# A change to a kernel

A Trainium2 kernel in Tile. Each change is traced through the code before it is run; then its result is given, and at the end why.

## The inputs

From the reference program:

~~~python
D_MODEL = 1024
BATCH = 1
SEQ = 512
DEPTH = 1
D_MIX = D_MODEL
D_CONF = D_MIX // 4
D_ATT = D_MIX // 4
D_SC = D_MIX // 4
D_POOL = D_MIX - D_CONF - D_ATT - D_SC
HEAD_DIM = 64
N_ATT_HEADS = D_ATT // HEAD_DIM
CONF_KERNEL = 31
SC_KERNEL = 3
POOL_WINDOWS = (2, 4, 8, 16)
N_POOL_GROUPS = len(POOL_WINDOWS)
POOL_GROUP_DIM = D_POOL // N_POOL_GROUPS
D_FF = 4 * D_MODEL
D_PLE = 256
Q_BLOCK = 128
EPS = 1e-6
SPLITS = (2 * D_CONF, D_ATT, D_ATT, D_ATT, N_ATT_HEADS, D_SC, D_SC, D_SC, D_POOL)
D_IN = sum(SPLITS)
SPLIT_IDX = tuple(int(s) for s in np.cumsum(SPLITS)[:-1])
HQ_A = 8
HKV_A = 2
DH_A = 64
WINDOW = 128
BLOCK_A = 128
H_B = 4
DK_B = 128
DV_B = 256
GK_RANK = 16
GATE_NORMALIZER = 16.0
CHUNK_B = 64
SUB_B = 16
D_FF_2 = 2816
CONV_W = 3
QA_W = HQ_A * DH_A
KVA_W = HKV_A * DH_A
QKB_W = H_B * DK_B
VB_W = H_B * DV_B
SPLITS_2 = (QA_W, KVA_W, KVA_W, QKB_W, QKB_W, VB_W, VB_W, GK_RANK, D_MODEL, D_MODEL)
_drawn_inputs = setup_inputs
def setup_inputs(seed=0):
    out = dict(first_inputs(seed))
    for name, value in second_inputs(seed + 1).items():
        if name != "x":
            out[name + "_2"] = value
    return out
def setup_inputs(seed=0):
    import zlib
    import numpy as np
    out = dict(_drawn_inputs(seed))
    spreads = {}
    factors = {'b_forget': 8.0,
     'conf_ln_g': 3.285,
     'conf_ln_b': 8.0,
     'pool_scale': 2.877,
     'g_ple_pre': 5.432,
     'ln_mix_g_2': 3.074,
     'q_norm_g_2': 8.0,
     'k_norm_g_2': 8.0,
     'sinks_2': 200.0,
     'b_gk_2': 7.726,
     'gla_norm_g_2': 7.176,
     'ln_ffn_g_2': 2.71,
     'conv_b_2': 8.0}
    for name, (base, spread) in spreads.items():
        noise = np.random.default_rng([zlib.crc32(name.encode()), seed]).standard_normal(out[name].shape)
        drawn = base * np.exp(spread * noise) if base else spread * noise
        out[name] = jnp.asarray(drawn.astype(out[name].dtype))
    for name, factor in factors.items():
        out[name] = (out[name] * factor).astype(out[name].dtype)
    return out
~~~

## The kernel

This version passes the check below. Parts that the changes do not touch are left out, as marked.

~~~python
import itertools
from contextlib import ExitStack
import numpy as np
import concourse.bacc as bacc
import concourse.bass as bass
import concourse.tile as tile
from concourse import mybir
from concourse.bass_utils import run_bass_kernel_spmd
F32 = mybir.dt.float32
F32R = mybir.dt.float32r
BF16 = mybir.dt.bfloat16
U8 = mybir.dt.uint8
I32 = mybir.dt.int32
AF = mybir.ActivationFunctionType
ALU = mybir.AluOpType
AX = mybir.AxisListType
P = 128
S = 512
D = 1024
KT = D // P
NB = S // P
EPS = 1e-6
NEG = -1.0e30
CONF_KERNEL = 31
POOL_WINDOWS = (2, 4, 8, 16)
D_FF = 4096
HT = D_FF // P
D_FF_2 = 2816
HT2 = D_FF_2 // P
HCUT = (0, 11, 22, 32)
LEVELS = (64, 32, 16, 8, 4, 2, 1)
Z1 = dict(conf_a=0, conf_b=256, q=512, k=768, v=1024, f=1280, sc_h=1284, sc_b=1540, sc_c=1796, pool=2052)
Z2 = dict(qa=0, ka=512, va=640, qb=768, kb=1280, vb=1792, rb=2816, gk=3840, ga=3856, gb=4880)
_PRM = [
# ... lines 35 to 40 left out
PRM = {}
# ... lines 42 to 45 left out
NPRM = _o
def _range(c, n=P):
    return tuple(range(c, c + n))
def weight_plan():
    plan = []
    def chunk(name, blocks, pool=False):
        plan.append((name, blocks, pool))
    def kouter(name, tiles, ks, per=2, pool=0):
        for n, i in enumerate(range(0, len(ks), per)):
            chunk(name, [(k, c) for k in ks[i : i + per] for c in tiles], pool and n % pool == pool - 1)
    def mtile(name, c, ks, per=8, pool=False):
        for i in range(0, len(ks), per):
            chunk(name, [(k, c) for k in ks[i : i + per]], pool)
# ... lines 59 to 75 left out
    def ple(i):
        chunk("p", [(k, _range(0, S)) for k in range(2)])
        chunk("w_ple_proj", [(k, _range(m * P)) for m in range(4 * i, 4 * i + 4) for k in range(2)])
# ... lines 79 to 93 left out
    def head(h):
        if h:
            chunk("w_in_2", [(k, _range(z["vb"] + 256 * h, 256)) for k in range(4)])
            chunk("w_in_2", [(k, _range(z["vb"] + 256 * h, 256)) for k in range(4, 8)])
        mtile("w_in_2", _range(z["qb"] + h * P), k8)
        mtile("w_in_2", _range(z["kb"] + h * P), k8)
    def gate(h):
        for m in (2 * h, 2 * h + 1):
            mtile("w_in_2", _range(z["rb"] + m * P), k8)
# ... lines 103 to 130 left out
PLAN = weight_plan()
CHUNK_COLS = [sum(len(c) for _, c in blocks) for _, blocks, _ in PLAN]
NWT = sum(CHUNK_COLS) * P
WMAX = max(CHUNK_COLS)
RAW_BUFS = 3
SPL_BUFS = 3
LOAD_AHEAD = 4
SPLIT_AHEAD = 2
class SumSq:
    def __init__(self, bd):
        self.bd, self.parts = bd, []
        self.a = None
    def add(self, src, scale=1.0, last=False, eng=None):
        bd = self.bd
        if self.a is None:
            self.a = bd.sp.tile([P, S], F32, tag="acc", name=bd.name("acc"), bufs=2)
            self.parts.append(self.a)
            bd.nc.scalar.activation(self.a, src, AF.Square, scale=scale)
            return
        q = bd.sp.tile([P, S], F32, tag="sq", name=bd.name("sq"), bufs=2)
        bd.nc.scalar.activation(q, src, AF.Square, scale=scale)
        if last:
            self.parts.append(q)
        else:
            (eng or bd.nc.vector).tensor_tensor(self.a, self.a, q, ALU.add)
class Builder:
    def __init__(self, tc, A, ctx):
        self.tc, self.nc, self.A, self.ctx = tc, tc.nc, A, ctx
        self.n = 0
        self.const = ctx.enter_context(tc.tile_pool(name="const", bufs=1))
        self.wp = ctx.enter_context(tc.tile_pool(name="wp", bufs=1))
        self.sp = ctx.enter_context(tc.tile_pool(name="sp", bufs=1))
        self.raws, self.spl = [], []
        self.wpos = 0
        self.clock, self.tasks = 0.0, []
    def name(self, s):
        self.n += 1
        return f"{s}_{self.n}"
    def load_consts(self):
        nc, A, c = self.nc, self.A, self.const
        def ld(n, shape, dt=F32):
            t = c.tile(shape, dt, name=n)
            nc.scalar.dma_start(t, A[n])
            return t
        warm = c.tile([P, 1], F32, name="warm0")
# ... lines 176 to 180 left out
        self.ones = c.tile([P, P], F32, name="ones")
        nc.vector.memset(self.ones, 1.0)
        self.eps = c.tile([P, 1], F32, name="eps")
        nc.vector.memset(self.eps, EPS)
    def load_more_consts(self):
        nc, A, c = self.nc, self.A, self.const
        def ld(n, shape, dt=F32):
            t = c.tile(shape, dt, name=n)
            nc.sync.dma_start(t, A[n])
            return t
        tmp = self.wp.tile([P, WMAX], F32, tag="raw", name="masks", bufs=RAW_BUFS)
        nc.sync.dma_start(tmp[:, :960], A["masks"])
        self.identb = c.tile([P, P], BF16, name="identb")
        nc.vector.tensor_copy(self.identb, self.ident)
        self.cmask = c.tile([P, P], BF16, name="cmask")
        nc.vector.tensor_copy(self.cmask, tmp[:, 0:128])
        self.smask = c.tile([P, 256], BF16, name="smask")
        nc.vector.tensor_copy(self.smask, tmp[:, 128:384])
        self.lmask = c.tile([P, 7 * 256 + 512], U8, name="lmask")
        for i, (o, w) in enumerate([(384 + 64 * i, 64) for i in range(7)] + [(832, 128)]):
            nc.vector.tensor_copy(
                self.lmask[:, i * 256 : i * 256 + NB * w].rearrange("p (c k) -> p c k", c=NB),
# ... lines 203 to 205 left out
        self.hconf = c.tile([P, 2 * CONF_KERNEL], F32, name="hconf")
        nc.vector.tensor_scalar(self.hconf, self.p("conf_dw"), 0.5, None, ALU.mult)
        self.hlg = c.tile([P, 2], F32, name="hlg")
        nc.vector.tensor_scalar(self.hlg, self.p("conf_ln_g"), 0.5, None, ALU.mult)
        self.hlb = c.tile([P, 2], F32, name="hlb")
        nc.vector.tensor_scalar(self.hlb, self.p("conf_ln_b"), 0.5, None, ALU.mult)
        self.hple = c.tile([P, 8], F32, name="hple")
        nc.vector.tensor_scalar(self.hple, self.p("g_ple_post"), 0.5, None, ALU.mult)
        self.gqk = c.tile([P, 1], F32, name="gqk")
        nc.vector.tensor_tensor(self.gqk, self.p("gq"), self.p("gk"), ALU.mult)
    def p(self, n, i=None, w=1):
        o, tot = PRM[n]
        if i is None:
            return self.prm[:, o : o + tot]
        return self.prm[:, o + i : o + i + w]
    def _dma(self, i):
        cols = CHUNK_COLS[i]
        off = sum(CHUNK_COLS[:i]) * P
        raw = self.wp.tile([P, WMAX], F32, tag="raw", name=f"raw{i}", bufs=RAW_BUFS)
        self.nc.sync.dma_start(
            raw[:, :cols], self.A["wst"][off : off + cols * P].rearrange("(p c) -> p c", p=P)
        )
        self.raws.append(raw)
    def _split(self, i):
        nc = self.nc
        cols = CHUNK_COLS[i]
        hi = self.wp.tile([P, WMAX], F32R, tag="whi", name=f"whi{i}", bufs=SPL_BUFS)
        lo = self.wp.tile([P, WMAX], F32R, tag="wlo", name=f"wlo{i}", bufs=SPL_BUFS)
        raw = self.raws[i]
        with self.tc.high_priority():
            nc.scalar.activation(hi[:, :cols], raw[:, :cols], AF.Copy)
            eng = nc.gpsimd if PLAN[i][2] else nc.vector
            eng.tensor_tensor(lo[:, :cols], raw[:, :cols], hi[:, :cols].bitcast(F32), ALU.subtract)
        self.spl.append((hi, lo))
    def prefetch(self):
        while len(self.raws) < min(len(PLAN), self.wpos + LOAD_AHEAD):
            self._dma(len(self.raws))
        while len(self.spl) < min(len(PLAN), self.wpos + SPLIT_AHEAD):
            self._split(len(self.spl))
    def nextw(self, ahead=True):
        i = self.wpos
        self.wpos += 1
        if ahead:
            self.prefetch()
        while len(self.raws) <= i:
            self._dma(len(self.raws))
        while len(self.spl) <= i:
            self._split(len(self.spl))
        hi, lo = self.spl[i]
        out, c = [], 0
        for _, cols in PLAN[i][1]:
            out.append((hi[:, c : c + len(cols)], lo[:, c : c + len(cols)]))
            c += len(cols)
        return out
    def spawn(self, delay, gen):
        task = [self.clock + delay, gen]
        self.tasks.append(task)
        return task
    def tick(self, us):
        self.clock += us
        for task in list(self.tasks):
            if task[0] <= self.clock:
                self._step(task)
    def _step(self, task):
        d = next(task[1], None)
        if d is None:
            self.tasks.remove(task)
        else:
            task[0] = self.clock + d
    def finish(self, task):
        while task in self.tasks:
            self._step(task)
    def mm3(self, ps, w, x, first, last, **kw):
        mm = self.nc.tensor.matmul
        (wh, wl), (xh, xl) = w, x
        mm(ps, wl, xh, start=first, stop=False, **kw)
        mm(ps, wh, xh, start=False, stop=False, **kw)
        mm(ps, wh, xl, start=False, stop=last, **kw)
    def mm3_tok(self, ps, x, w, first, last):
        mm = self.nc.tensor.matmul
        (wh, wl), (xh, xl) = w, x
        mm(ps, xh, wl, start=first, stop=False)
        mm(ps, xh, wh, start=False, stop=False)
        mm(ps, xl, wh, start=False, stop=last)
    def mm(self, *a, **k):
        self.nc.tensor.matmul(*a, **k)
    def kouter(self, nm, xs, ks=range(8), per=2):
        pss = [self.mmps() for _ in range(nm)]
        ks = list(ks)
        mm = self.nc.tensor.matmul
        for i in range(0, len(ks), per):
            w = self.nextw()
            for a, k in enumerate(ks[i : i + per]):
                first, last = i + a == 0, i + a == len(ks) - 1
                xh, xl = xs[k]
                for m in range(nm):
                    wh, wl = w[a * nm + m]
                    mm(pss[m], wl, xh, start=first, stop=False)
                    mm(pss[m], wh, xh, start=False, stop=False)
                self.tick(nm * 0.43)
                for m in range(nm):
                    wh, wl = w[a * nm + m]
                    mm(pss[m], wh, xl, start=False, stop=last)
                self.tick(nm * 0.215)
        return pss
    def mtile(self, xs, ks=range(8), per=8):
        ps = self.mmps()
        ks = list(ks)
        for i in range(0, len(ks), per):
            w = self.nextw()
            for a, k in enumerate(ks[i : i + per]):
                self.mm3(ps, w[a], xs[k], i + a == 0, i + a == len(ks) - 1)
                self.tick(0.645)
        return ps
    def split(self, src, hi, lo, scale=None):
        nc = self.nc
        h32 = hi.bitcast(F32)
        if scale is None:
            nc.scalar.activation(hi, src, AF.Copy)
            nc.vector.tensor_tensor(lo, src, h32, ALU.subtract)
        else:
            nc.scalar.activation(hi, src, AF.Copy if isinstance(scale, float) else AF.Identity, scale=scale)
            nc.vector.scalar_tensor_tensor(lo, src, scale, h32, ALU.mult, ALU.subtract)
    def rsqrt(self, r, src, scale):
        V = self.nc.vector
        w = src.shape[1]
        x, t = (self.sp.tile([P, w], F32, tag=f"nr{i}{w}", name=self.name("nr"), bufs=2) for i in "xt")
        V.tensor_scalar(x, src, scale, EPS, ALU.mult, ALU.add)
        V.tensor_scalar(r.bitcast(I32), x.bitcast(I32), -0.5, float(0x5F1FFFF9), ALU.mult, ALU.add)
        for c, d in ((-0.703952253, 0.703952253 * 2.38924456), (-0.50000016, 1.50000047)):
            V.tensor_tensor(t, r, r, ALU.mult)
            V.scalar_tensor_tensor(t, t, c, x, ALU.mult, ALU.mult)
            V.scalar_tensor_tensor(r, t, d, r, ALU.add, ALU.mult)
    def rstd_tok(self, parts, scale, sel=None, n=1, tag="rc", ptag="aux", sqrt=False):
        nc = self.nc
        sel = self.ones[:, :1] if sel is None else sel
        ps = self.aux("st", ptag)
        for i, a in enumerate(parts):
            for b in range(NB):
                self.mm(
                    ps[:, b * n : (b + 1) * n], a[:, b * P : (b + 1) * P], sel, start=(i == 0 and b == 0),
                    stop=(i == len(parts) - 1), skip_group_check=True,
                )
        r = self.sp.tile([P, NB * n], F32, tag=tag, name=self.name(tag), bufs=3)
        if sqrt:
            nc.scalar.activation(r, ps[:, : NB * n], AF.Sqrt, bias=self.eps, scale=scale)
            nc.vector.reciprocal(r, r)
        else:
            self.rsqrt(r, ps[:, : NB * n], scale)
        return r
    def bcast(self, r, ptag="aux"):
        nc = self.nc
        ps = self.aux("bc", ptag)
        dg = self.sp.tile([P, S], F32, tag="dg", name=self.name("dg"), bufs=1)
        idb = self.ident.rearrange("p (o k) -> p o k", o=1).to_broadcast([P, 2, P])
        for i in range(2):
            s = slice(i * 256, i * 256 + 256)
            rb = r[:, 2 * i : 2 * i + 2].rearrange("p (b o) -> p b o", o=1).to_broadcast([P, 2, P])
            nc.vector.tensor_tensor(dg[:, s].rearrange("p (b k) -> p b k", b=2), idb, rb, ALU.mult)
            self.mm(ps[:, s], self.ones, dg[:, s], start=True, stop=True)
        return ps
    def bcast_sb(self, r, ptag="aux"):
        ps = self.bcast(r, ptag)
        R = self.sp.tile([P, S], F32, tag="rst", name=self.name("R"), bufs=2)
        self.nc.scalar.activation(R, ps, AF.Copy)
        return R
    def rchain(self, sq, scale, ptag="aux", sqrt=False):
        self.rc = self.rstd_tok(sq.parts, scale, ptag=ptag, sqrt=sqrt)
        yield 1.2 if sqrt else 2.4
        self.R = self.bcast_sb(self.rc, ptag)
    def sumsq(self):
        return SumSq(self)
    def pair(self, pool, tag, bufs):
        hi = pool.tile([P, S], F32R, tag=tag + "h", name=self.name(tag + "h"), bufs=bufs)
        lo = pool.tile([P, S], F32R, tag=tag + "l", name=self.name(tag + "l"), bufs=bufs)
        return hi, lo
    def psum_phase(self, ctx, name, **tags):
        self.banks, self.cycle = {}, itertools.cycle(["mm"])
        for tag, bufs in tags.items():
            pool = self.tc.tile_pool(name=name + tag, bufs=bufs, space=bass.MemoryType.PSUM, reuse_waits="tile")
            self.banks[tag] = ctx.enter_context(pool)
    def aux(self, what, tag="aux"):
        return self.banks[tag].tile([P, S], F32, tag=tag, name=self.name(what))
    def mmps(self):
        return self.aux("mm", next(self.cycle))
    def post_norm(self, sq, mg, gpost, gpre, spill=None, fill=None):
        nc = self.nc
        sq2 = self.sumsq()
        xs = []
        V, SC = nc.vector, nc.scalar
        E = mybir.EngineType
        with self.tc.manual_schedule(engines={E.DVE, E.Activation, E.PE}):
            fill = fill() if fill else iter(())
            ev = [next(fill, None)]
            r = self.rstd_tok(sq.parts, 1.0 / D, ptag="sw", sqrt=True)
            ev.append(next(fill, None))
            R = self.bcast(r, "sw")
            ev += fill
            for m in range(8):
                if m < len(ev) and ev[m]:
                    ev[m]()
                V.scalar_tensor_tensor(mg[m], mg[m], gpost[:, m : m + 1], R, ALU.mult, ALU.mult)
                V.tensor_tensor(self.h[m], self.h[m], mg[m], ALU.add)
                hi, lo = self.pair(self.xp, "x", 8)
                xs.append((hi, lo))
                SC.activation(hi, self.h[m], AF.Identity, scale=self.p(gpre, m))
                if m:
                    self.lo_split(m - 1, xs, gpre)
                if spill is not None:
                    nc.sync.dma_start(spill[m], self.h[m])
            self.lo_split(7, xs, gpre)
        for m in range(8):
            sq2.add(self.h[m], eng=nc.gpsimd)
        return xs, sq2
    def lo_split(self, m, xs, gpre):
        hi, lo = xs[m]
        self.nc.vector.scalar_tensor_tensor(lo, self.h[m], self.p(gpre, m), hi.bitcast(F32), ALU.mult, ALU.subtract)
    def block1_mixer(self):
        nc, A = self.nc, self.A
        V, SC = nc.vector, nc.scalar
        hip = self.tc.high_priority
        with self.tc.tile_pool(name="m1", bufs=1) as pl, ExitStack() as ctx:
            self.psum_phase(ctx, "ps1", mm=4, lg=2, pt=1, aux=1)
            def t(tag, bufs, shape=None, dt=F32):
                return pl.tile(shape or [P, S], dt, tag=tag, name=self.name(tag), bufs=bufs)
            xs = []
            sq = self.sumsq()
            for k in range(8):
                hi, lo = self.pair(self.xp, "x", 8)
                self.split(self.h[k], hi, lo, self.p("g_mix_pre", k))
                xs.append((hi, lo))
            for k in range(8):
                sq.add(self.h[k], last=(k == 7))
            rc = self.rstd_tok(sq.parts, 1.0 / D)
            R = self.bcast_sb(rc)
            mix = [None] * 8
            pb0, pa0, pb1, pa1 = self.kouter(4, xs, per=1)
            conv = []
            for i, (pb, pa) in enumerate(((pb0, pa0), (pb1, pa1))):
                th, ga = t("s", 4), t("s", 4)
                up = t("pad", 4, [P, S + 32])
                nc.gpsimd.memset(up[:, :30], 0.0)
                with hip():
                    V.tensor_tensor(th, pb, R, ALU.mult)
                    V.tensor_tensor(ga, pa, R, ALU.mult)
                SC.activation(th, th, AF.Tanh, scale=0.5)
                V.scalar_tensor_tensor(up[:, 30 : 30 + S], th, 1.0, ga, ALU.add, ALU.mult)
                conv.append(up)
            self.load_more_consts()
            wpool = t("wpool", 1, [P, 256])
            nc.sync.dma_start(wpool, A["wpool"])
            one256 = t("one256", 1, [P, P])
            V.memset(one256, 1.0 / 256.0)
# ... lines 459 to 461 left out
            for b in range(NB):
                ps = self.mmps()[:, :260]
                for k in range(8):
                    xh, xl = xs[k]
                    self.mm3_tok(ps, (xh[:, b * P : b * P + P], xl[:, b * P : b * P + P]), w[k], k == 0, k == 7)
                with hip():
                    SC.activation(vtok[:, b, :], ps[:, :256], AF.Identity, scale=rc[:, b : b + 1])
                    V.scalar_tensor_tensor(
                        lf[:, b, :], ps[:, 256:260], rc[:, b : b + 1], self.p("b_forget", 0, 4), ALU.mult, ALU.add
# ... lines 471 to 475 left out
            lfp = t("lfp", 1, [P, NB, P])
            nc.gpsimd.memset(lfp, 0.0)
            V.scalar_tensor_tensor(lfp[:, :, 0:128:32], lf, 0.0, l1, ALU.min, ALU.subtract)
            psc = self.aux("psc")
# ... lines 480 to 545 left out
            for i in range(2):
# ... lines 547 to 574 left out
                self.mm(ps, wpool[:, i * P : (i + 1) * P], d, start=True, stop=True)
                mix[6 + i] = self.pair(pl, "mix", 4)
                self.split(ps, *mix[6 + i], self.p("pool_scale", i))
            us = []
# ... lines 579 to 586 left out
            for i in range(2):
                self.mm(pm, one256, us[i], start=(i == 0), stop=(i == 1))
            sq = self.sumsq()
            for i in range(2):
                V.tensor_tensor(us[i], us[i], pm, ALU.subtract)
                sq.add(us[i], last=(i == 1))
            Rc = self.bcast(self.rstd_tok(sq.parts, 1.0 / 256, ptag="lg"), "lg")
            ys = []
            for i in range(2):
                u = us[i]
                V.tensor_tensor(u, u, Rc, ALU.mult)
                th = t("s", 4)
                SC.activation(th, u, AF.Tanh, scale=self.hlg[:, i : i + 1], bias=self.hlb[:, i : i + 1])
                V.tensor_scalar(u, u, self.p("conf_ln_g", i), self.p("conf_ln_b", i), ALU.mult, ALU.add)
                V.scalar_tensor_tensor(th, th, 1.0, u, ALU.add, ALU.mult)
# ... lines 602 to 605 left out
            for m in range(2):
                ps = self.aux("pw", "lg")
                for k in range(2):
                    self.mm3(ps, w[2 * m + k], ys[k], k == 0, k == 1)
                mix[m] = self.pair(self.xp, "x", 8)
                self.split(ps, *mix[m])
            mg = [self.mgp.tile([P, S], F32, tag="mg", name=self.name("mg"), bufs=8) for _ in range(8)]
            sq = self.sumsq()
            def evac(m, ps):
                sq.add(ps, last=(m == 7))
                SC.activation(mg[m], ps, AF.Copy)
                if m == 4:
                    w = self.sp.tile([P, 1], F32, name="warm1")
                    SC.activation(w, mg[m][:, :1], AF.Sqrt, bias=self.eps, scale=0.0)
# ... lines 620 to 625 left out
    def block1_mlp(self, sq, mg, spill):
        nc, A = self.nc, self.A
        V, SC = nc.vector, nc.scalar
        hip = self.tc.high_priority
        with self.tc.tile_pool(name="f1", bufs=1, reuse_waits="tile") as pl, ExitStack() as ctx:
            self.cycle = itertools.cycle(["mm"] * 4 + ["gl"] * 2)
            ctx.enter_context(self.tc.manual_schedule(engines={mybir.EngineType.PE}))
            def t(tag, bufs, shape=None, dt=F32):
                return pl.tile(shape or [P, S], dt, tag=tag, name=self.name(tag), bufs=bufs)
            pe = []
            def ple_proj():
                p_ = self.nextw()
                w = self.nextw(False)
                for m in range(4):
                    ps = self.mmps()
                    for k in range(2):
                        self.mm3(ps, w[2 * m + k], p_[k], k == 0, k == 1)
                    e = t("pe", 8)
                    pe.append(e)
                    yield lambda e=e, ps=ps: SC.activation(e, ps, AF.Copy)
            xs, sq = self.post_norm(sq, mg, self.p("g_mix_post"), "g_mlp_pre", fill=ple_proj)
            mg = [self.mgp.tile([P, S], F32, tag="mg", name=self.name("mg"), bufs=8) for _ in range(8)]
            def up_evac(ps):
                a = t("s", 3)
                V.scalar_tensor_tensor(a, ps, 0.0, R, ALU.max, ALU.mult)
                SC.activation(a, a, AF.Square)
                pr = self.pair(pl, "hid", HCUT[1])
                self.split(a, *pr)
                return pr
            hid = {}
            rt = self.spawn(19.0, self.rchain(sq, 1.0 / D, "sw", True))
            pss = self.kouter(4, xs)
            pss.append(self.mtile(xs))
            self.finish(rt)
            R = self.R
            sq = self.sumsq()
            for i, ps in enumerate(pss):
                hid[i] = up_evac(ps)
            for c in range(len(HCUT) - 1):
# ... lines 665 to 668 left out
                for m in range(8):
                    ps = self.mtile(hid, ks, 6)
                    if c == 0:
                        SC.activation(mg[m], ps, AF.Copy)
                    else:
                        V.tensor_tensor(mg[m], mg[m], ps, ALU.add)
                    if c == len(HCUT) - 2:
                        sq.add(mg[m], last=(m == 7))
            xs, sq = self.post_norm(sq, mg, self.p("g_mlp_post"), "g_ple_pre", fill=ple_proj)
            rt = self.spawn(19.0, self.rchain(sq, 1.0 / D, "sw", True))
            pss = self.kouter(4, xs)
            pss.append(self.mtile(xs))
            self.finish(rt)
            R = self.R
            sq = self.sumsq()
            def gate_evac(m, ps):
                a = t("s", 3)
                V.tensor_tensor(a, ps, R, ALU.mult)
                SC.activation(a, a, AF.Tanh, scale=0.5)
                V.scalar_tensor_tensor(pe[m], a, 1.0, pe[m], ALU.add, ALU.mult)
                sq.add(pe[m], 0.5, eng=nc.gpsimd)
            for m, ps in enumerate(pss):
                gate_evac(m, ps)
            gate_evac(5, self.mtile(xs))
            st, bc = self.aux("st", "sw"), self.aux("bc", "sw")
            dg = self.sp.tile([P, S], F32, tag="dg", name=self.name("dg"), bufs=1)
            r = self.sp.tile([P, NB], F32, tag="rc", name=self.name("rc"), bufs=3)
            parts = sq.parts + [self.sp.tile([P, S], F32, tag="sq", name=self.name("sq"), bufs=2) for _ in range(2)]
            idb = self.ident.rearrange("p (o k) -> p o k", o=1).to_broadcast([P, 2, P])
            def sums(i, hf):
                for b in (2 * hf, 2 * hf + 1):
                    self.mm(
                        st[:, b : b + 1], parts[i][:, b * P : (b + 1) * P], self.ones[:, :1], start=(i == 0 and b == 0),
                        stop=(i == 2), skip_group_check=True,
                    )
            def first_sums():
                sums(0, 0)
                sums(0, 1)
                yield from ()
            def chain(hf):
                s = slice(256 * hf, 256 * hf + 256)
                sums(1, hf)
                sums(2, hf)
                rb = r[:, 2 * hf : 2 * hf + 2]
                self.rsqrt(rb, st[:, 2 * hf : 2 * hf + 2], 1.0 / D)
                V.tensor_tensor(
                    dg[:, s].rearrange("p (b k) -> p b k", b=2), idb,
                    rb.rearrange("p (b o) -> p b o", o=1).to_broadcast([P, 2, P]), ALU.mult,
                )
                yield 2.2
                self.mm(bc[:, s], self.ones, dg[:, s], start=True, stop=True)
            def norm(m, s):
                V.scalar_tensor_tensor(pe[m][:, s], pe[m][:, s], self.hple[:, m : m + 1], bc[:, s], ALU.mult, ALU.mult)
                V.tensor_tensor(self.h[m][:, s], self.h[m][:, s], pe[m][:, s], ALU.add)
                hi, lo = xs2[m]
                SC.activation(hi[:, s], self.h[m][:, s], AF.Identity, scale=self.p("ln_mix_g", m))
                V.scalar_tensor_tensor(
                    lo[:, s], self.h[m][:, s], self.p("ln_mix_g", m), hi[:, s].bitcast(F32), ALU.mult, ALU.subtract
                )
            halves = (slice(0, 256), slice(256, 512))
            self.spawn(6.0, first_sums())
            w = [self.nextw(), self.nextw()]
            last = [(m, self.mmps(), t("s", 3)) for m in (6, 7)]
            xs2 = [self.pair(self.xp, "x", 8) for _ in range(8)]
            order = ctx.enter_context(ExitStack())
            order.enter_context(self.tc.manual_schedule(engines={mybir.EngineType.DVE}))
            for hf, s in enumerate(halves):
                for m, ps, a in last:
                    for k in range(8):
                        self.mm3(ps[:, s], w[m - 6][k], [x[:, s] for x in xs[k]], k == 0, k == 7)
                        self.tick(0.323)
                    if hf and m == 7:
                        self.finish(first)
                        norm(0, halves[0])
                    V.tensor_tensor(a[:, s], ps[:, s], R[:, s], ALU.mult)
                    SC.activation(a[:, s], a[:, s], AF.Tanh, scale=0.5)
                    V.scalar_tensor_tensor(pe[m][:, s], a[:, s], 1.0, pe[m][:, s], ALU.add, ALU.mult)
                    SC.activation(parts[m - 5][:, s], pe[m][:, s], AF.Square, scale=0.5)
                task = self.spawn(2.0, chain(hf))
                if hf == 0:
                    first = task
            xs = xs2
            for m in range(1, 4):
                norm(m, halves[0])
            zqp = [self.mmps() for _ in range(4)]
            w = self.nextw() + self.nextw()
            for s in halves:
                if s is halves[1]:
                    self.finish(task)
                    for m in range(4):
                        norm(m, s)
                    for m in range(4, 8):
                        norm(m, slice(0, S))
                    order.close()
                    sq = self.sumsq()
                    for m in range(8):
                        sq.add(self.h[m], eng=nc.gpsimd)
                        nc.sync.dma_start(spill[m], self.h[m])
                for k in range(4):
                    for m in range(4):
                        self.mm3(
                            zqp[m][:, s], w[4 * k + m], [x[:, s] for x in xs[k]], k == 0 and s is halves[0], False,
                            skip_group_check=True,
                        )
                    self.tick(1.29)
            for k in (4, 6):
                w = self.nextw()
                for a in range(2):
                    for m in range(4):
                        self.mm3(zqp[m], w[4 * a + m], xs[k + a], False, k + a == 7, skip_group_check=True)
            return xs, sq, zqp
    def block2_mixer(self, xs, sq, zqp, spill):
        nc, A = self.nc, self.A
        V, SC = nc.vector, nc.scalar
        hp = self.tc.high_priority
        with ExitStack() as ctx:
            pl = ctx.enter_context(self.tc.tile_pool(name="m2", bufs=1, reuse_waits="tile"))
            self.cycle = itertools.cycle(["mm"])
            gctx = ctx.enter_context(ExitStack())
            gl = gctx.enter_context(self.tc.tile_pool(name="m2g", bufs=1, reuse_waits="tile"))
            def t(tag, dt=F32):
                return (pl if tag in "wy" else gl).tile([P, S], dt, tag=tag, name=self.name(tag), bufs=BUFS2[tag])
            def g_(tag, bufs, shape, dt=F32):
                return gl.tile(shape, dt, tag=tag, name=self.name(tag), bufs=bufs)
            def tok_group(dst, n, per):
                pss = [self.mmps()[:, :n] for _ in range(NB)]
                for i in range(0, 8, per):
                    w = self.nextw()
                    for a in range(per):
                        k = i + a
                        xh, xl = xs[k]
                        for b in range(NB):
                            s = slice(b * P, (b + 1) * P)
                            self.mm3_tok(pss[b], (xh[:, s], xl[:, s]), w[a], k == 0, k == 7)
                with hp():
                    for b in range(NB):
                        SC.activation(dst[:, b, :], pss[b], AF.Identity, scale=rc[:, b : b + 1])
            zq, zk = [t("w") for _ in range(4)], t("w")
            rc = self.rstd_tok(sq.parts, 1.0 / D, ptag="gl")
            R = self.bcast_sb(rc, "gl")
            vt = g_("vt", 1, [P, NB, 400])
            tok_group(vt, 400, 2)
            pg = self.aux("pg", "gl")
            for b in range(NB):
# ... lines 813 to 816 left out
            for x in kts:
                nc.gpsimd.memset(x, 0.0)
            pr_ = self.aux("pr_", "sw")
            for j in range(4):
                with hp():
                    V.tensor_tensor(zq[j], zqp[j], R, ALU.mult)
                sq = t("w")
                SC.activation(sq, zq[j], AF.Square)
                for n in range(NB):
                    c = n * 8 + j * 2
                    self.mm(pr_[:, c : c + 2], sq[:, n * P : (n + 1) * P], self.bsel, start=True, stop=True)
            ps = self.mtile(xs)
            with hp():
                V.tensor_tensor(zk, ps, R, ALU.mult)
            sq = t("w")
            SC.activation(sq, zk, AF.Square)
            rq = self.sp.tile([P, 32], F32, tag="rq", name="rq", bufs=1)
            self.rsqrt(rq, pr_[:, :32], 1.0 / 64)
            V.tensor_scalar(rq, rq, 0.125, None, ALU.mult)
            rk = self.rstd_tok([sq], 1.0 / 64, self.bsel, 2, "rk", "sw")
            dg = self.sp.tile([P, S], F32, tag="dg", name=self.name("dg"), bufs=1)
            pk = self.aux("pk", "sw")
            for b in range(NB):
                s = slice(b * P, (b + 1) * P)
                for g in range(2):
                    V.tensor_scalar(dg[:, g * 256 : g * 256 + P], self.ident, rk[:, 2 * b + g : 2 * b + g + 1], None, ALU.mult)
                    self.mm(pk[64 * g : 64 * g + 64, s], self.ones[:, :64], dg[:, g * 256 : g * 256 + P], start=True, stop=True)
            V.scalar_tensor_tensor(zk, zk, self.gqk, pk, ALU.mult, ALU.mult)
            ya = [t("ya") for _ in range(4)]
            def head_in(h):
                if h == 0:
                    vh = [vt[:, c, 144:400] for c in range(NB)]
                else:
                    vb = g_("vb", 2, [P, NB, 256])
                    tok_group(vb, 256, 4)
# ... lines 852 to 859 left out
                ps = self.aux("gk", "gl")
                self.mm(ps, self.wgk[:, h * P : (h + 1) * P], gkT, start=True, stop=True)
                l1 = t("gt")
                SC.activation(l1, ps, AF.Abs, bias=self.p("b_gk", h))
# ... lines 864 to 867 left out
                for c in range(NB):
                    s = slice(c * P, (c + 1) * P)
                    V.tensor_tensor_scan(b_[:, s], self.ones, l1[:, s], 0.0, ALU.mult, ALU.add)
                return q, k, b_, vh
            def gla_head(h, q, k, b, vh):
                at = t("at")
                nc.gpsimd.memset(at, 0.0)
                ps = self.aux("lv", "gl")
                for c in range(NB):
                    s = slice(c * P, (c + 1) * P)
                    self.mm(ps[:, s], k[:, s], q[:, s], start=True, stop=True)
                V.copy_predicated(at, self.lmask[:, 7 * 256 :], ps)
                for li, B in enumerate(LEVELS):
                    nb = S // (2 * B)
                    def halves(x):
                        v = x.rearrange("p (n two b) -> p n two b", two=2, b=B)
                        return v[:, :, 0, :], v[:, :, 1, :]
                    def packed(x):
                        return x.rearrange("p (n b) -> p n b", b=B)
                    b0, b1 = halves(b)
                    r = b0[:, :, B - 1 : B].to_broadcast([P, nb, B])
                    q1 = halves(q)[1]
                    eq = g_("eq", 2, [P, 256])
                    V.tensor_tensor(packed(eq), b1, r, ALU.subtract)
                    SC.activation(eq, eq, AF.Exp, scale=1.0 / 16)
                    V.tensor_tensor(packed(eq), q1, packed(eq), ALU.mult)
                    if B > 1:
                        ek, kt = g_("ek", 2, [P, 256]), kts[li % 2]
                        V.tensor_tensor(packed(ek), b0, r, ALU.subtract)
                        SC.activation(ek, ek, AF.Exp, scale=-1.0 / 16)
                        V.tensor_tensor(halves(kt)[0], halves(k)[0], packed(ek), ALU.mult)
                    else:
                        kt = k
                    ps = self.aux("lv", "gl")
                    for c in range(NB):
                        self.mm(ps[:, c * 64 : c * 64 + 64], kt[:, c * P : (c + 1) * P], eq[:, c * 64 : c * 64 + 64], start=True, stop=True)
                    V.copy_predicated(halves(at)[1], packed(self.lmask[:, li * 256 : li * 256 + 256]), packed(ps[:, :256]))
                qe = t("gt")
                SC.activation(qe, b, AF.Exp, scale=1.0 / 16)
# ... lines 907 to 950 left out
            def head_gate(h):
                for e in range(2):
                    ps = self.mtile(xs)
                    z_, th = t("gz"), t("y")
                    with hp():
                        V.tensor_tensor(z_, ps, R, ALU.mult)
                        SC.activation(th, z_, AF.Tanh, scale=0.5)
                    V.scalar_tensor_tensor(th, th, 1.0, z_, ALU.add, ALU.mult)
                    y.append(th)
# ... lines 960 to 1013 left out
            def sig_gate():
                ps = self.mtile(xs)
                g = t("w")
                with hp():
                    V.tensor_tensor(g, ps, R, ALU.mult)
                    SC.activation(g, g, AF.Tanh, scale=0.5)
                return g
# ... lines 1021 to 1053 left out
            mp = ctx.enter_context(self.tc.tile_pool(name="m2m", bufs=1, reuse_waits="tile"))
            hp2 = self.ctx.enter_context(self.tc.tile_pool(name="hp2", bufs=1, side="right", reuse_waits="tile"))
            for m in range(8):
                h = hp2.tile([P, S], F32, name=f"hb{m}")
# ... lines 1058 to 1075 left out
            def evac(m, ps):
                V.tensor_tensor(self.h[m], self.h[m], ps, ALU.add)
                pr = self.pair(self.xp, "x", 8)
                self.split(self.h[m], *pr, self.p("ln_ffn_g", m))
                xs2.append(pr)
                sq.add(self.h[m], last=(m == 7))
# ... lines 1082 to 1086 left out
    def block2_ffn(self, xs, sq):
        nc, A = self.nc, self.A
        V, SC = nc.vector, nc.scalar
        with self.tc.tile_pool(name="f2", bufs=1, reuse_waits="tile") as pl, ExitStack() as ctx:
            self.psum_phase(ctx, "ps4", mm=7, aux=1)
            def t(tag, bufs, shape=None, dt=F32):
                return pl.tile(shape or [P, S], dt, tag=tag, name=self.name(tag), bufs=bufs)
# ... lines 1094 to 1111 left out
            R = self.bcast_sb(self.rstd_tok(sq.parts, 1.0 / D))
# ... lines 1113 to 1127 left out
def build(tc, A):
    nc = tc.nc
    with ExitStack() as ctx:
        bd = Builder(tc, A, ctx)
        dr = ctx.enter_context(tc.tile_pool(name="dr", bufs=1, space=bass.MemoryType.DRAM))
        spill = [dr.tile([P, S], F32, name=f"spill{m}") for m in range(8)]
        bd.xp = ctx.enter_context(tc.tile_pool(name="xp", bufs=1))
        bd.load_consts()
        with tc.tile_pool(name="hp", bufs=1) as hp, tc.tile_pool(name="mgp", bufs=1) as bd.mgp:
            bd.h = []
            for k in range(8):
                h = hp.tile([P, S], F32, name=f"h{k}")
# ... lines 1140 to 1146 left out
        xs, sq = bd.block2_mixer(xs, sq, zqp, spill)
# ... lines 1148 to 1150 left out
def _layout(i):
    f = np.float32
    g = {k: np.asarray(v) for k, v in i.items()}
    W = {
# ... lines 1155 to 1162 left out
    for (name, blocks, _), cols in zip(PLAN, CHUNK_COLS):
# ... lines 1164 to 1169 left out
    def tiles(x):
        x = x.reshape(-1, x.shape[-1] // P, P)
        return x.transpose(2, 1, 0).reshape(P, -1)
    def rep(x):
        return np.repeat(x.reshape(1, -1), P, 0)
# ... lines 1175 to 1180 left out
    prm = dict(
# ... lines 1182 to 1186 left out
        ln_mix_g=tiles(g["ln_mix_g_2"]), gq=np.tile(g["q_norm_g_2"][0], 2)[:, None], gk=np.tile(g["k_norm_g_2"][0], 2)[:, None],
# ... lines 1188 to 1212 left out
def kernel(**inputs):
    arrays = _layout(inputs)
    nc = bacc.Bacc("TRN2", target_bir_lowering=False, num_devices=1)
    A = {n: nc.dram_tensor(n, a.shape, mybir.dt.from_np(a.dtype), kind="ExternalInput").ap() for n, a in arrays.items()}
    A["out"] = nc.dram_tensor("out", (8, P, S), F32, kind="ExternalOutput").ap()
    with tile.TileContext(nc, schedule_with_timeline_sim=True) as tc:
        build(tc, A)
    r = run_bass_kernel_spmd(nc, [arrays], core_ids=[0])
    return np.ascontiguousarray(r.results[0]["out"].reshape(1, D, S).transpose(0, 2, 1))
~~~

## The check

Each version is built for the chip and then run in the instruction-level simulator with its race detector on. The run must end, and the outputs must be finite and agree with the reference within bounds. A version can fail by a data race, a semaphore race, a deadlock, NaN or inf, wrong values, a read of memory that it has not written, or a refusal by the build. The simulator fills memory that was never written with NaN and refuses most reads of bytes that still belong to an earlier tile. Tile gives a tile its slot at its first write; tiles of one tag take their slots in the order in which the code first writes them, while other ready work may be reordered; a deadlock over slots is found when the kernel is built.

## Change 1, to the kernel above

~~~diff
--- before.py
+++ after.py
@@ -326,7 +326,7 @@
         else:
             nc.scalar.activation(hi, src, AF.Copy if isinstance(scale, float) else AF.Identity, scale=scale)
             nc.vector.scalar_tensor_tensor(lo, src, scale, h32, ALU.mult, ALU.subtract)
-    def rsqrt(self, r, src, scale):
+    def rsqrt(self, r, src, scale, between=lambda: None):
         V = self.nc.vector
         w = src.shape[1]
         x, t = (self.sp.tile([P, w], F32, tag=f"nr{i}{w}", name=self.name("nr"), bufs=2) for i in "xt")
@@ -334,8 +334,11 @@
         V.tensor_scalar(r.bitcast(I32), x.bitcast(I32), -0.5, float(0x5F1FFFF9), ALU.mult, ALU.add)
         for c, d in ((-0.703952253, 0.703952253 * 2.38924456), (-0.50000016, 1.50000047)):
             V.tensor_tensor(t, r, r, ALU.mult)
+            between()
             V.scalar_tensor_tensor(t, t, c, x, ALU.mult, ALU.mult)
+            between()
             V.scalar_tensor_tensor(r, t, d, r, ALU.add, ALU.mult)
+            between()
     def rstd_tok(self, parts, scale, sel=None, n=1, tag="rc", ptag="aux", sqrt=False):
         nc = self.nc
         sel = self.ones[:, :1] if sel is None else sel
@@ -710,73 +713,102 @@
                 sums(1, hf)
                 sums(2, hf)
                 rb = r[:, 2 * hf : 2 * hf + 2]
-                self.rsqrt(rb, st[:, 2 * hf : 2 * hf + 2], 1.0 / D)
+                self.rsqrt(rb, st[:, 2 * hf : 2 * hf + 2], 1.0 / D, between)
                 V.tensor_tensor(
                     dg[:, s].rearrange("p (b k) -> p b k", b=2), idb,
                     rb.rearrange("p (b o) -> p b o", o=1).to_broadcast([P, 2, P]), ALU.mult,
                 )
                 yield 2.2
                 self.mm(bc[:, s], self.ones, dg[:, s], start=True, stop=True)
-            def norm(m, s):
+            def upd(m, s):
                 V.scalar_tensor_tensor(pe[m][:, s], pe[m][:, s], self.hple[:, m : m + 1], bc[:, s], ALU.mult, ALU.mult)
+                between()
                 V.tensor_tensor(self.h[m][:, s], self.h[m][:, s], pe[m][:, s], ALU.add)
+                SC.activation(xs2[m][0][:, s], self.h[m][:, s], AF.Identity, scale=self.p("ln_mix_g", m))
+            def lo(m, s):
                 hi, lo = xs2[m]
-                SC.activation(hi[:, s], self.h[m][:, s], AF.Identity, scale=self.p("ln_mix_g", m))
                 V.scalar_tensor_tensor(
                     lo[:, s], self.h[m][:, s], self.p("ln_mix_g", m), hi[:, s].bitcast(F32), ALU.mult, ALU.subtract
                 )
-            halves = (slice(0, 256), slice(256, 512))
-            self.spawn(6.0, first_sums())
+            def gate_a(m, s):
+                V.tensor_tensor(last[m - 6][1][:, s], last[m - 6][0][:, s], R[:, s], ALU.mult)
+                SC.activation(last[m - 6][1][:, s], last[m - 6][1][:, s], AF.Tanh, scale=0.5)
+            def gate_b(m, s):
+                V.scalar_tensor_tensor(pe[m][:, s], last[m - 6][1][:, s], 1.0, pe[m][:, s], ALU.add, ALU.mult)
+                SC.activation(parts[m - 5][:, s], pe[m][:, s], AF.Square, scale=0.5)
+            def gate_mm(m, s):
+                for k in range(8):
+                    self.mm3(last[m - 6][0][:, s], w[m - 6][k], [x[:, s] for x in xs[k]], k == 0, k == 7)
+                    self.tick(0.323)
+            def between():
+                f = next(rest, None)
+                if f:
+                    f()
+            rest = iter(())
+            ha, hb = slice(0, 256), slice(256, 512)
+            self.spawn(5.0, first_sums())
             w = [self.nextw(), self.nextw()]
-            last = [(m, self.mmps(), t("s", 3)) for m in (6, 7)]
+            last = [(self.mmps(), t("s", 3)) for m in (6, 7)]
             xs2 = [self.pair(self.xp, "x", 8) for _ in range(8)]
             order = ctx.enter_context(ExitStack())
             order.enter_context(self.tc.manual_schedule(engines={mybir.EngineType.DVE}))
-            for hf, s in enumerate(halves):
-                for m, ps, a in last:
-                    for k in range(8):
-                        self.mm3(ps[:, s], w[m - 6][k], [x[:, s] for x in xs[k]], k == 0, k == 7)
-                        self.tick(0.323)
-                    if hf and m == 7:
-                        self.finish(first)
-                        norm(0, halves[0])
-                    V.tensor_tensor(a[:, s], ps[:, s], R[:, s], ALU.mult)
-                    SC.activation(a[:, s], a[:, s], AF.Tanh, scale=0.5)
-                    V.scalar_tensor_tensor(pe[m][:, s], a[:, s], 1.0, pe[m][:, s], ALU.add, ALU.mult)
-                    SC.activation(parts[m - 5][:, s], pe[m][:, s], AF.Square, scale=0.5)
-                task = self.spawn(2.0, chain(hf))
-                if hf == 0:
-                    first = task
-            xs = xs2
-            for m in range(1, 4):
-                norm(m, halves[0])
+            for m in (6, 7):
+                gate_mm(m, ha)
+                gate_a(m, ha)
+                gate_b(m, ha)
+            task = self.spawn(1.3, chain(0))
+            gate_mm(6, hb)
+            gate_a(6, hb)
+            gate_mm(7, hb)
+            self.finish(task)
+            upd(0, ha)
+            gate_b(6, hb)
+            upd(1, ha)
+            lo(0, ha)
+            gate_a(7, hb)
+            upd(2, ha)
+            gate_b(7, hb)
+            lo(1, ha)
             zqp = [self.mmps() for _ in range(4)]
             w = self.nextw() + self.nextw()
-            for s in halves:
-                if s is halves[1]:
-                    self.finish(task)
-                    for m in range(4):
-                        norm(m, s)
-                    for m in range(4, 8):
-                        norm(m, slice(0, S))
-                    order.close()
-                    sq = self.sumsq()
-                    for m in range(8):
-                        sq.add(self.h[m], eng=nc.gpsimd)
-                        nc.sync.dma_start(spill[m], self.h[m])
-                for k in range(4):
-                    for m in range(4):
-                        self.mm3(
-                            zqp[m][:, s], w[4 * k + m], [x[:, s] for x in xs[k]], k == 0 and s is halves[0], False,
-                            skip_group_check=True,
-                        )
-                    self.tick(1.29)
+            def start(k, s):
+                for m in range(4):
+                    self.mm3(
+                        zqp[m][:, s], w[4 * k + m], [x[:, s] for x in xs2[k]], k == 0 and s is ha, False,
+                        skip_group_check=True,
+                    )
+                self.tick(1.29)
+            rest = iter([lambda: lo(2, ha), lambda: upd(3, ha), lambda: lo(3, ha)])
+            for k in range(2):
+                start(k, ha)
+            task = self.spawn(0.0, chain(1))
+            self.tick(0.0)
+            for f in rest:
+                f()
+            for k in range(2, 4):
+                start(k, ha)
+            self.finish(task)
+            upd(0, hb)
+            for m in range(1, 4):
+                upd(m, hb)
+                lo(m - 1, hb)
+            for m in range(4, 8):
+                upd(m, slice(0, S))
+                lo(m - 1, hb if m == 4 else slice(0, S))
+            lo(7, slice(0, S))
+            order.close()
+            sq = self.sumsq()
+            for m in range(8):
+                sq.add(self.h[m], eng=nc.gpsimd)
+                nc.sync.dma_start(spill[m], self.h[m])
+            for k in range(4):
+                start(k, hb)
             for k in (4, 6):
                 w = self.nextw()
                 for a in range(2):
                     for m in range(4):
-                        self.mm3(zqp[m], w[4 * a + m], xs[k + a], False, k + a == 7, skip_group_check=True)
-            return xs, sq, zqp
+                        self.mm3(zqp[m], w[4 * a + m], xs2[k + a], False, k + a == 7, skip_group_check=True)
+            return xs2, sq, zqp
     def block2_mixer(self, xs, sq, zqp, spill):
         nc, A = self.nc, self.A
         V, SC = nc.vector, nc.scalar
~~~

### Trace

1. The diff, hunk by hunk.
 - `rsqrt` gains `between=lambda: None`, called after each of the three operations of its two rounds, so six calls.
 - `chain(hf)` passes `between` into `rsqrt`; its buffers are `st`, `bc`, `r`, `dg` as before.
 - `norm` becomes `upd` (`pe`, `between()`, `h`, hi) and `lo` (lo from `h` and hi), on `xs2` tiles, tags `xh`/`xl`, 8 slots each.
 - `gate_a`, `gate_b`, `gate_mm` hold the old gate body; `last` is now two `(ps, a)` pairs.
 - `between()` pulls one closure from `rest`; `rest` starts empty.
 - The first-sums spawn moves from 6.0 to 5.0, and chain 0 from 2.0 to 1.3.
 - The two-half loop is written out flat; `start(k, s)` fills `zqp`.
 - `rest` is loaded with `lo(2, ha)`, `upd(3, ha)`, `lo(3, ha)` before chain 1.
 - `xs2` replaces `xs` in the tail and in the return.

2. Names and indices. `last[m - 6]` gives 0 and 1 for m = 6, 7, and `parts[m - 5]` gives 1 and 2, as before. `w` is a shared closure cell: `gate_mm` runs while it holds two chunks. `start` runs while it holds `nextw() + nextw()`, indexed 4*k+m from 0 to 15. It is rebound for k = 4 and 6 only after `start(3, hb)`. `xs` stays the gate input, and `gate_mm` still reads that. These lookups all resolve.

3. Does the first sum still come before chain 0? `sums(0, 0)` carries the only `start=True` on `st`. The spawn is at clock + 5.0. `gate_mm(6, ha)` and `gate_mm(7, ha)` tick 16 times 0.323: 4.845 after 15 ticks, 5.168 after 16. So it runs on the last tick of m = 7. Chain 0 is spawned after that at +1.3 and steps on the fifth tick of `gate_mm(6, hb)` (1.615). Order kept: start first, then the accumulating sums.

4. Do chain 0's operands exist? `sums(1, 0)` and `sums(2, 0)` read `parts[1][:, ha]` and `parts[2][:, ha]`, written by `gate_b(6, ha)` and `gate_b(7, ha)` before the spawn. Its six `between()` calls find `iter(())` and do nothing. `self.finish(task)` then emits the `bc` matmul if it is not yet out, before `upd(0, ha)` reads `bc[:, ha]`.

5. The first `upd`/`lo` group, with `rest` still empty. `upd(0, ha)` writes hi 0, and `lo(0, ha)` comes after `upd(1, ha)`. `upd(2, ha)` writes hi 2, and `lo(1, ha)` follows. Every lo reads a hi written earlier in the text. The slots of `xs2` come free after `gate_mm(7, hb)`, the last reader of `xs`, which precedes `upd(0, ha)` on paper. No wait points backwards here.

6. `zqp` accumulation. `start(0, ha)` passes first=True, which clears the written bits of the bank. `start(0, hb)` passes False, so its columns, whose bits are clear, are overwritten. That matches the Trainium skill's PSUM page: a matmul without `first_mm` overwrites where the bit is clear. Disjoint columns of one bank make this sound. `skip_group_check=True` is kept.

7. Now the interleave for chain 1. The code is:
 `rest = iter([lambda: lo(2, ha), lambda: upd(3, ha), lambda: lo(3, ha)])`
 `start(0, ha)` and `start(1, ha)` only tick; chain 0 and `first_sums` are already gone, so `rest` is untouched. Then `spawn(0.0, chain(1))` and `tick(0.0)` step chain 1 at once, up to `yield 2.2`. Its parts were written by `gate_b(6, hb)` and `gate_b(7, hb)`. In `rsqrt`, round one:
 - after `V.tensor_tensor(t, r, r, ALU.mult)`, call 1 takes `lo(2, ha)`. It reads hi 2, written by `upd(2, ha)`; sound.
 - after the first `scalar_tensor_tensor`, call 2 takes `upd(3, ha)`.

8. Inside that call 2, what does `upd` emit? Its body is:
 `V.scalar_tensor_tensor(pe[m][:, s], ...)`
 `between()`
 `V.tensor_tensor(self.h[m][:, s], ...)`
 `SC.activation(xs2[m][0][:, s], ...)`
 The inner `between()` runs `next(rest, None)` on the same list iterator, which a nested call may advance. What remains is `lo(3, ha)`, so it is emitted there and then, between the `pe[3]` product and the `h[3]` add. Emission order is: `pe[3]` product, lo 3, `h[3]` add, hi 3.

9. Is hi 3 written by anything before this lo 3? `xs2[3]` comes from `self.pair(self.xp, "x", 8)`, which only makes tiles. The printed writers of `xs2[3][0]` are `upd(3, ha)`, whose activation follows the nested call, and `upd(3, hb)`, far later. Yet lo 3 has operand `hi[:, s].bitcast(F32)`. So the first access to that tile is a read, in program order, on a DVE queue held to text order by `manual_schedule(engines={mybir.EngineType.DVE})`. Tile takes its dependencies from program order, so the later activation counts as a write after the read, not as its source. No schedule can put the write first.

10. What does that read find? The tile gets its slot at its first write, which has not occurred; the tag's slots were those of the old `xs` pairs. The bytes are either another tile's or unwritten. The same instruction also reads `h[3]` before the add, so its value would be wrong anyway. Calls 3 to 6 then find `rest` empty, `for f in rest` does nothing, and no later line redoes `lo(3, ha)`: the hb group issues `lo(m - 1, hb)`, which covers only the other half of tile 3. Then `start(3, ha)` would multiply with that low part.

11. Remaining places. `self.finish(task)` puts out the `bc[:, hb]` matmul before `upd(0, hb)`. In the hb group `upd` calls `between()` on an exhausted iterator, so lo m always follows upd m. For m = 4 to 7 both use `slice(0, S)`, except that `lo(3, hb)` is chosen at m == 4, which fits tile 3. The `spill` DMAs read `h` after every update in the text. Nothing else fails. The chunk plan's pool flags sit in left-out lines of weight_plan, and the verdict does not depend on them.

12. Weighing. One fault, certain on every schedule: `upd(3, ha)` pulls `lo(3, ha)` through its own inner `between()`, so lo 3 reads `xs2[3]` hi before any write to that tile. The wrong `h[3]` operand in the same instruction would show only later as wrong values. A builder refusal of a read from an unwritten tile is possible, but the fault is the same. The forecast is a failure by a read of memory never written or still another tile's.

Verdict before the run: it reads memory that it has not written, or goes out of bounds (chance of passing: 3 in 100).

### Result

The version read memory that it had not written, or went out of bounds.

~~~text
RuntimeError: Attempt to read data for sbuf tensor xh_508_4667 (id: 761) accessed memory that's potentially conflicting with
  - xh_451_4337 (line 382, 
~~~

## Trying a fix

Steps 8 and 9 found it: `xh_508_4667` (id 761) is the hi of `xs2[3]`, read before its first write; `xh_451_4337` is the old `xs[3]` hi. The message is cut after line 382. `upd` must not pull from `rest`; its `between()` serves nothing else.

~~~diff
--- before.py
+++ after.py
@@ -723,5 +723,4 @@
             def upd(m, s):
                 V.scalar_tensor_tensor(pe[m][:, s], pe[m][:, s], self.hple[:, m : m + 1], bc[:, s], ALU.mult, ALU.mult)
-                between()
                 V.tensor_tensor(self.h[m][:, s], self.h[m][:, s], pe[m][:, s], ALU.add)
                 SC.activation(xs2[m][0][:, s], self.h[m][:, s], AF.Identity, scale=self.p("ln_mix_g", m))
~~~

The first three calls in `rsqrt` now emit `lo(2, ha)`, the whole of `upd(3, ha)`, then `lo(3, ha)`, so hi 3 is written before it is read. Every other `upd` met an empty `rest`, so nothing else changes and no tile is added. The remaining risk is a slot deadlock behind the fixed vector order, since weight splits stand before `upd(3, ha)`. The earlier version also kept such splits before later updates, which makes a pass likely. Chance of passing: 88 in 100.

The patched version passed the check.

The run confirms that dropping the nested `between()` clears the stale read and that no slot deadlock stood behind it; the patched version was not run on a chip. The patch cures the fault without adding order. It gives up only the pull inside `upd`, which served the faulty spot alone, while the interleave of chain 1 through `rsqrt` stays. The printed code shows no other place to mend.

## Why change 1 failed

The rule that decides comes from the code and the stated check: program order makes the dependency, so a read that stands before a tile's first write has no source, and the simulator refuses most reads of bytes that still belong to an earlier tile, this one included. Before the change, `norm` wrote hi directly before lo and pulled nothing between them.

A chip would be harmed (not run): the low part is built from the un-updated `h[3]` and stale hi, and nothing recomputes that half before `start(3, ha)`.

The trace in hindsight. Step 8 decided it, and steps 9 and 10 carry it to the stale read; these deciding steps hold. Step 11 slips without effect: chain 1 yields 2.2, and the ticks of 1.29 in `start(2, ha)` and `start(3, ha)` add up to 2.58, so a tick has already put out the `bc[:, hb]` matmul and `self.finish(task)` finds nothing left to do; the order it claims still holds. Step 10's choice between another tile's bytes and unwritten ones is settled: an older `xh` tile's. Step 12's possible refusal by the builder did not occur. The second flaw named in step 10, lo 3 reading `h[3]` before its add, is absent from the patched version. No deciding step rested on left-out lines.

To carry over. When queued closures are pulled between instructions, check whether a closure itself pulls from the same iterator, and write out the emitted order with the nested pull, looking for a consumer placed before its producer.
